# A change to a kernel

A Trainium2 kernel in Tile for eight cores. Each change is traced through the code before it is run; then its result is given, and at the end why.

## The inputs

From the reference program:

~~~python
D_MODEL = 1024
BATCH = 1
SEQ = 1024
DEPTH = 2
N_A_LAYERS = DEPTH // 2
N_B_LAYERS = DEPTH - N_A_LAYERS
M_EXPAND = 2
M_D_INNER = M_EXPAND * D_MODEL
M_HEADDIM = 64
M_HEADS = M_D_INNER // M_HEADDIM
M_GROUPS = 4
M_D_STATE = 128
M_D_CONV = 4
M_CHUNK = 128
M_CONV_DIM = M_D_INNER + 2 * M_GROUPS * M_D_STATE
M_IN_DIM = 2 * M_D_INNER + 2 * M_GROUPS * M_D_STATE + M_HEADS
SB_HEAD_DIM = 64
SB_HEADS = D_MODEL // SB_HEAD_DIM
SB_WIDTH = SB_HEADS * SB_HEAD_DIM
SB_BLOCK = 128
EPS = 1e-6
kernel_name = 'yoco_mamba2_stickbreaking_adaln'
_drawn_inputs = setup_float32
def setup_float32(seed: int = 0) -> dict:
    key = jax.random.key(0)
    ks = jax.random.split(key, 24)
    f32 = jnp.float32
    def nrm(k, shape, fan_in, mult=1.0):
        return jax.random.normal(k, shape, f32) * (mult * fan_in ** -0.5)
    def gain(k, shape):
        return 1.0 + 0.05 * jax.random.normal(k, shape, f32)
    def small(k, shape):
        return 0.01 * jax.random.normal(k, shape, f32)
    x = jax.random.normal(ks[0], (BATCH, SEQ, D_MODEL), f32)
    c = jax.random.normal(ks[1], (BATCH, D_MODEL), f32)
    ada_w = nrm(ks[2], (DEPTH, D_MODEL, 3 * D_MODEL), D_MODEL, 0.5)
    ada_b = small(ks[3], (DEPTH, 3 * D_MODEL))
    norm_g = gain(ks[4], (DEPTH, D_MODEL))
    m_in_w = nrm(ks[5], (N_A_LAYERS, D_MODEL, M_IN_DIM), D_MODEL)
    m_conv_w = nrm(ks[6], (N_A_LAYERS, M_D_CONV, M_CONV_DIM), M_D_CONV)
    m_conv_b = small(ks[7], (N_A_LAYERS, M_CONV_DIM))
    dt0 = jnp.exp(jax.random.uniform(ks[8], (N_A_LAYERS, M_HEADS), f32,
                                     np.log(1e-3).astype(np.float32), np.log(1e-1).astype(np.float32)))
    m_dt_bias = dt0 + jnp.log(-jnp.expm1(-dt0))
    m_a_log = jnp.log(jax.random.uniform(ks[9], (N_A_LAYERS, M_HEADS), f32, 1.0, 16.0))
    m_d = 1.0 + 0.1 * jax.random.normal(ks[10], (N_A_LAYERS, M_HEADS), f32)
    m_norm_g = gain(ks[11], (N_A_LAYERS, M_D_INNER))
    m_out_w = nrm(ks[12], (N_A_LAYERS, M_D_INNER, D_MODEL), M_D_INNER)
    kv_ada_w = nrm(ks[13], (D_MODEL, 2 * D_MODEL), D_MODEL, 0.5)
    kv_ada_b = small(ks[14], (2 * D_MODEL,))
    kv_norm_g = gain(ks[15], (D_MODEL,))
    kv_w = nrm(ks[16], (D_MODEL, 2 * SB_WIDTH), D_MODEL)
    sb_in_w = nrm(ks[17], (N_B_LAYERS, D_MODEL, 2 * SB_WIDTH), D_MODEL)
    sb_out_w = nrm(ks[18], (N_B_LAYERS, SB_WIDTH, D_MODEL), SB_WIDTH)
    final_g = gain(ks[19], (D_MODEL,))
    return {'x': x, 'c': c, 'ada_w': ada_w, 'ada_b': ada_b, 'norm_g': norm_g,
            'm_in_w': m_in_w, 'm_conv_w': m_conv_w, 'm_conv_b': m_conv_b,
            'm_dt_bias': m_dt_bias, 'm_a_log': m_a_log, 'm_d': m_d,
            'm_norm_g': m_norm_g, 'm_out_w': m_out_w,
            'kv_ada_w': kv_ada_w, 'kv_ada_b': kv_ada_b, 'kv_norm_g': kv_norm_g, 'kv_w': kv_w,
            'sb_in_w': sb_in_w, 'sb_out_w': sb_out_w, 'final_g': final_g}
def setup_float32(seed=0):
    import zlib
    import numpy as np
    out = dict(_drawn_inputs(seed))
    spreads = {}
    factors = {'ada_b': 4.536,
     'm_conv_b': 8.0,
     'm_d': 2.99,
     'm_norm_g': 3.998,
     'kv_ada_b': 8.0,
     'kv_norm_g': 7.829}
    for name, (base, spread) in spreads.items():
        noise = np.random.default_rng([zlib.crc32(name.encode()), seed]).standard_normal(out[name].shape)
        drawn = base * np.exp(spread * noise) if base else spread * noise
        out[name] = __import__('jax').numpy.asarray(drawn.astype(out[name].dtype))
    for name, factor in factors.items():
        out[name] = (out[name] * factor).astype(out[name].dtype)
    return out
def setup_inputs():
    return {k: jnp.asarray(v).astype(jnp.bfloat16) for k, v in setup_float32(0).items()}
~~~

## The kernel

This version passes the check below. Parts that the changes do not touch are left out, as marked.

~~~python
import itertools
from contextlib import ExitStack
import concourse.bass as bass
from concourse import mybir
from concourse.libnrt import PhysicalAddress
from concourse.replica_groups import get_dma_mask_from_physical, logical_to_physical_core_id
BF = mybir.dt.bfloat16
F32 = mybir.dt.float32
F16 = mybir.dt.float16
ACT = mybir.ActivationFunctionType
ALU = mybir.AluOpType
GROUPS = [list(range(8))]
EPS = 1e-6
NLE = "natural_log_exp_and_others"
SILU = "silu_and_others"
SPLUS = "softplus"
def input_shard_spec():
    eight = ("core_a", "core_b", "hbm")
    return {
        "c": (None, eight),
        "ada_w": (None, eight, None),
        "kv_ada_w": (eight, None),
    }
def kernel(tc, ins, outs):
    with tc.manual_schedule(engines={mybir.EngineType.Activation}):
        body(tc, ins, outs)
def interleave(*gens):
    live = [[g, n] for g, n in gens]
    while live:
        for item in list(live):
            for _ in range(item[1]):
                try:
                    next(item[0])
                except StopIteration:
                    live.remove(item)
                    break
def run(g):
    for _ in g:
        pass
def body(tc, ins, outs):
    nc = tc.nc
    out = outs[0]
    pid = nc.partition_id()
    grp = pid // 2
    V, S, P, T = nc.vector, nc.scalar, nc.gpsimd, nc.tensor
    es = ExitStack()
    with es:
        cst = es.enter_context(tc.sbuf_pool(name="cst", bufs=1))
        ps = es.enter_context(tc.psum_pool(name="ps", bufs=1))
        esa = ExitStack()
        pa = esa.enter_context(tc.sbuf_pool(name="pa", bufs=1))
        def psum(shape, dt=F32, tag="mm"):
            return ps.tile(shape, dt, tag=tag, bufs={"mm": 3, "pac": 2, "aux": 1, "tr": 2}[tag], name=tag)
        def sb(shape, dt=BF, name=None, pool=None):
            return (pool or cst).tile(shape, dt, name=name)
        def tt(o, a, b, op, eng=None):
            return (eng or V).tensor_tensor(out=o, in0=a, in1=b, op=op)
        def act(o, i, f, **kw):
            return S.activation(out=o, in_=i, func=f, **kw)
        def mm(o, l, r, st, sp, **kw):
            return T.matmul(o, l, r, start=st, stop=sp, **kw)
        def exchange(dst, src, nm, repeat=None, rearrange=None):
            with tc.collective(replica_groups=GROUPS, shared_outs=[dst], sems=1, stream=nm) as cc:
                (s,) = cc.sems
                inc = cc.remote_dma_broadcast_einops(dst, src, remote_sem=s, repeat=repeat, rearrange=rearrange)
                cc.wait_inc(s, inc, acquire=[dst])
        def gather_on_rank0(dst, src, nm):
            with tc.collective(replica_groups=GROUPS, shared_outs=[dst], sems=1, stream=nm) as cc:
                (sem,) = cc.sems
                for arm in tc.SwitchCoreId([mybir.EngineType.Pool]):
                    rank = arm.logical % 8
                    phys = [logical_to_physical_core_id(arm.logical - rank + r, arm.node_id_4) for r in range(8)]
                    to = PhysicalAddress.from_phys(phys[0], node_id=arm.node_id_4)
                    masks = [get_dma_mask_from_physical(p, phys[0]) for p in phys]
                    cc.remote_dma(dst[:, rank, :], src, remote_sem=sem, pid=to.pnc, routing_id=to.rid, dma_engine_mask=masks[rank])
                    if rank == 0:
                        cc.wait_inc(sem, sum(bin(m).count("1") for m in masks), acquire=[dst])
        def pair_share(dst, src, nm):
            with tc.collective(replica_groups=GROUPS, shared_outs=[dst], sems=1, stream=nm) as cc:
                (sem,) = cc.sems
                for arm in tc.SwitchCoreId([mybir.EngineType.Pool]):
# ... lines 82 to 84 left out
                    for r in (rank, rank ^ 1):
# ... lines 86 to 88 left out
                        inc += bin(get_dma_mask_from_physical(phys[r], phys[rank])).count("1")
                    cc.wait_inc(sem, inc, acquire=[dst])
        pe = esa.enter_context(tc.sbuf_pool(name="pe", bufs=1))
        ccol = sb([128, 1], BF, "ccol")
        xnat = sb([128, 1024], BF, "xnat", pe)
        adaA = sb([128, 2048], BF, "adaA", pe)
        adaB = sb([128, 6144], BF, "adaB", pa)
        prm = [sb([64, 128], BF, f"prm{i}", pe) for i in range(2)]
        S.dma_start(out=ccol[:], in_=ins["c"].rearrange("a p -> p a"))
        nc.sync.dma_start(out=adaA[:], in_=ins["ada_w"][0, :, 0:2048])
        for q in range(2):
            nc.sync.dma_start(out=xnat[64 * q:64 * q + 64, :], in_=ins["x"][0][bass.ds(pid * 64 + 512 * q, 64), :])
        nc.sync.dma_start(out=prm[0][0:48, :], in_=ins["ada_b"].rearrange("l (a p) -> (l a) p", p=128))
        nc.sync.dma_start(out=prm[0][48:64, :], in_=ins["norm_g"].rearrange("l (a p) -> (l a) p", p=128))
        cwr = ins["m_conv_w"][0]
        bc0 = grp * 128 + (pid % 2) * 512
        conv_cols = [pid * 256, pid * 256 + 128, bc0 + 2048]
        rows = [
            (0, ins["kv_ada_b"].rearrange("(a p) -> a p", p=128), 16),
            (16, ins["kv_norm_g"].rearrange("(a p) -> a p", p=128), 8),
            (24, ins["m_norm_g"].rearrange("l (a p) -> (l a) p", p=128), 16),
            (40, ins["final_g"].rearrange("(a p) -> a p", p=128), 8),
        ] + [(48 + 4 * i, cwr[:, bass.ds(c0, 128)], 4) for i, c0 in enumerate(conv_cols)]
        mw = ins["m_in_w"][0].rearrange("(k p) n -> p k n", p=128)
        wBCD = pa.tile([128, 8, 132], BF, name="wBCD")
        wX = pa.tile([128, 8, 256], BF, name="wX")
        wZ = pa.tile([128, 8, 256], BF, name="wZ")
        nc.sync.dma_start(out=wBCD[:, :, 0:128], in_=mw[:, :, bass.ds(bc0 + 4096, 128)])
        for r0, src, n in rows:
# ... lines 118 to 129 left out
        ident = sb([128, 128], BF, "ident")
        ones = sb([128, 128], BF, "ones")
        nones = sb([128, 128], F16, "nones")
        smask = sb([128, 128], BF, "smask")
        o1024 = sb([128, 128], BF, "o1024")
        o512 = sb([128, 128], BF, "o512")
        triU = sb([128, 128], BF, "triU")
        ntriI = sb([128, 128], F16, "ntriI")
        epsc = sb([128, 1], F32, "epsc")
# ... lines 139 to 143 left out
        P.affine_select(out=ident[:], in_=ones[:], pattern=[[1, 128]], compare_op=ALU.is_equal, fill=0.0, base=0, channel_multiplier=-1)
        P.affine_select(out=triU[:], in_=ones[:], pattern=[[1, 128]], compare_op=ALU.is_ge, fill=0.0, base=0, channel_multiplier=-1)
        ntriU = sb([128, 128], BF, "ntriU")
        P.affine_select(out=ntriU[:], in_=nones[:], pattern=[[1, 128]], compare_op=ALU.is_ge, fill=0.0, base=0, channel_multiplier=-1)
        P.affine_select(out=ntriI[:], in_=nones[:], pattern=[[-1, 128]], compare_op=ALU.is_ge, fill=0.0, base=0, channel_multiplier=1)
        P.memset(smask[:], 0.0)
        P.affine_select(out=smask[:], in_=smask[:], pattern=[[1, 128]], compare_op=ALU.is_gt, fill=-1e30, base=0, channel_multiplier=-1)
        nmask = sb([128, 4, 128], BF, "nmask")
        P.memset(nmask[:], 0.0)
        P.affine_select(out=nmask[:], in_=nmask[:], pattern=[[0, 4], [1, 128]], compare_op=ALU.is_ge, fill=-1e30, base=0, channel_multiplier=-1)
        S.preload_act_table_set(SILU)
        cact = sb([128, 1], BF, "cact")
        act(cact[:], ccol[:], ACT.Silu)
        S.preload_act_table_set(NLE)
        vec = sb([128, 64], F32, "vec")
        pcol = sb([128, 128], F32, "pcol")
        recs = {}
        def ada_part(src, lo, n, nm):
            pt = psum([128, n], F32, "pac")
            for i in range(n):
                mm(pt[:, i:i + 1], src[:, i * 128:(i + 1) * 128], cact[:], True, True)
            part = sb([128, n], F32, "part" + nm)
            V.tensor_copy(out=part[:], in_=pt[:])
            rec = recs[nm] = sb([128, 8, n], F32, "rec" + nm)
            exchange(rec[:], part[:], "ada" + nm, repeat="R p f -> S p R f")
            if nm == "a":
                V.tensor_copy(out=wX[0:1, 0, 0:1], in_=part[0:1, 0:1])
                load_late()
            with tc.high_priority():
                V.tensor_reduce(out=vec[:, lo:lo + n], in_=rec[:].rearrange("p r f -> p f r"), axis=mybir.AxisListType.X, op=ALU.add)
                tt(vec[:, lo:lo + n], vec[:, lo:lo + n], pcol[:, lo:lo + n], ALU.add)
        def warm(n, src):
            pw = psum([128, 512], tag="pac")
            for _ in range(n):
                mm(pw[:], ident[:], src, True, True)
        def mk_gs(scale_lo, g_lo, nm):
            t = sb([128, 8], F32, "gs" + nm)
            V.scalar_tensor_tensor(out=t[:], in0=vec[:, scale_lo:scale_lo + 8], scalar=1.0, in1=pcol[:, g_lo:g_lo + 8], op0=ALU.add, op1=ALU.mult)
            return t
        xT = sb([128, 2, 8, 64], BF, "xT")
        px = psum([128, 8, 128], BF, "aux")
        for j in range(8):
            T.transpose(px[:, j, :], xnat[:, j * 128:(j + 1) * 128], ident[:])
        for q in range(2):
            V.tensor_copy(out=xT[:, q], in_=px[:, :, 64 * q:64 * q + 64])
        def norm_T(src, pool, nm):
            sq = pool.tile([128, 8, 64], BF, name="sq" + nm)
            tt(sq[:], src, src, ALU.mult)
            pm = psum([128, 64], F32, "aux")
            for j in range(8):
                mm(pm[:], o1024[:], sq[:, j, :], j == 0, j == 7)
            r = pool.tile([128, 64], F32, name="r" + nm)
            act(r[:], pm[:], ACT.Ln, bias=epsc[:])
            act(r[:], r[:], ACT.Exp, scale=-0.5)
            return r
        def bc8(r):
            return r[:].unsqueeze(1).broadcast_to([128, 8, 64])
        def gather_T(src, dst, nm):
            for j in range(0, 8, 4):
                exchange(dst[j // 4][:], src[:, j:j + 4, :], f"g{nm}{j}", repeat="R p j t -> S p j R t")
        hA = [[cst.tile([128, 4, 8, 64], BF, name=f"hA{q}{i}") for i in range(2)] for q in range(2)]
        xn = [sb([128, 8, 64], BF, f"xn{q}") for q in range(2)]
        pp = psum([128, 2, 64], BF, "tr")
        T.transpose(pp[:, 0, :], prm[0][:], ident[0:64, 0:64])
        V.tensor_copy(out=pcol[:, 0:48], in_=pp[:, 0, 0:48])
        V.tensor_copy(out=pcol[:, 64:80], in_=pp[:, 0, 48:64])
        for q in range(2):
            r = rx = norm_T(xT[:, q], cst, f"x{q}")
            tt(xn[q][:], xT[:, q], bc8(r), ALU.mult)
        wsrc = sb([128, 512], BF, "wsrc", pe)
        V.memset(wsrc[:], 0.0)
        V.tensor_copy(out=wsrc[0:1, 0:1], in_=rx[0:1, 0:1])
        with tc.high_priority():
            ada_part(adaA, 0, 16, "a")
            gsA = mk_gs(8, 64, "A")
            for q in range(2):
# ... lines 220 to 224 left out
                gather_T(xn[q], hA[q], f"x{q}")
        warm(7, wsrc[:])
        warm(4, xn[0][:].rearrange("p j t -> p (j t)"))
        V.tensor_copy(out=wZ[0:1, 0, 0:1], in_=xn[1][0:1, 7, 0:1])
        nc.sync.dma_start(out=wZ[:], in_=mw[:, :, bass.ds(pid * 256, 256)])
        pp2 = psum([128, 64], BF, "tr")
        T.transpose(pp2[:, 0:60], prm[1][0:60], ident[0:60, 0:60])
        V.tensor_copy(out=pcol[:, 48:64], in_=pp2[:, 0:16])
        V.tensor_copy(out=pcol[:, 80:124], in_=pp2[:, 16:60])
        cwf = pcol[:, 112:124].rearrange("p (i j) -> p i j", i=3)
        def cols(h, k, t0, n):
            return h[k // 4][:, k % 4, t0 // 64:(t0 + n) // 64, :].rearrange("p a t -> p (a t)")
        def gated(t, ap):
            P.tensor_copy(out=t[0:1, 0, 0:1], in_=ap)
        wO = pa.tile([128, 16, 1024], BF, name="wO")
# ... lines 240 to 242 left out
        wG = sb([128, 8, 128], BF, "wG")
        wF = sb([128, 8, 1024], BF, "wF")
        kvw = ins["kv_w"].rearrange("(k p) n -> p k n", p=128)
        sbw = ins["sb_in_w"][0].rearrange("(k p) n -> p k n", p=128)
        adaB6 = adaB[:].rearrange("p (a b) -> p a b", a=6)
        pins = {}
        def after(nm, cond=True):
            return tc.issue_after(pins[nm].ins) if cond else ExitStack()
        def mk_shift(lo, nm):
            t = sb([128, 8], BF, "sh" + nm)
            pins["sh"] = V.tensor_copy(out=t[:], in_=vec[:, lo:lo + 8])
            return t
        def col_bias(pt, w, c0, sh):
            for k in range(8):
                mm(pt, w[:, k, c0:c0 + 128], sh[:, k:k + 1], k == 0, k == 7)
        def row_bias(pt, w, c0, n, sh):
            for k in range(8):
                mm(pt, sh[:, k:k + 1].broadcast_to([128, 128]), w[:, k, c0:c0 + n], k == 0, k == 7)
        dbias = sb([128, 4], F32, "dbias")
        V.tensor_copy(out=dbias[:], in_=dtb)
        aneg = sb([128, 4], F32, "aneg")
        act(aneg[:], alog, ACT.Exp)
        V.tensor_scalar(out=aneg[:], in0=aneg[:], scalar1=-1.0, scalar2=None, op0=ALU.mult)
# ... lines 266 to 270 left out
        V.tensor_copy(out=mng[:], in_=pcol[:, 88:104])
        cbf = sb([128, 3], F32, "cbf")
        V.tensor_copy(out=cbf[:], in_=cb[:])
        tmp = esa.enter_context(tc.sbuf_pool(name="tmp", bufs=2, reuse_waits="tile"))
        dt = sb([128, 8, 4], F32, "dt")
        am = sb([128, 8, 4], BF, "am")
# ... lines 277 to 280 left out
        def dt_stage(q):
# ... lines 282 to 287 left out
            raw = tmp.tile(b, F32, name="raw")
            tt(raw[:], pdt[:], dbias[:].unsqueeze(1).broadcast_to(b), ALU.add)
            yield
            ax = tmp.tile(b, F32, name="ax")
# ... lines 292 to 306 left out
        u = [pa.tile([128, 1028], BF, name=f"u{i}") for i in range(3)]
        for i in range(3):
            V.memset(u[i][:, 0:3], 0.0)
        xbc = [pa.tile([128, 1024], BF, name=f"xbc{i}") for i in range(3)]
        bc = [pa.tile([128, 2, 512], BF, name=f"bc{q}") for q in range(2)]
        sz = pa.tile([128, 8, 256], BF, name="sz")
        wsel = {0: (wX, 0), 1: (wX, 128), 2: (wBCD, 0)}
        accs = {}
        def inproj_xbc(q, order=(2, 0, 1)):
            for i in order:
# ... lines 317 to 322 left out
                acc = tmp.tile([128, 512], F32, name=f"acc{q}{i}", bufs=1)[:]
# ... lines 324 to 329 left out
        def silu_xbc(q, tiles):
            hs = slice(512 * q, 512 * q + 512)
            for i in tiles:
                act(xbc[i][:, hs], accs[q, i], ACT.Silu)
                if i == 2:
                    pair_share(bc[q][:], xbc[i][:, hs], f"bc{q}")
        def z_stage(q):
            for c in range(4):
                pt = psum([128, 256])
                for k in range(8):
                    pins["z"] = mm(pt[:], cols(hA[q], k, c * 128, 128), wZ[:, k, :], k == 0, k == 7)
                if c == 0:
                    yield
                act(sz[:, 4 * q + c, :], pt[:], ACT.Silu)
                if c == 1:
                    yield
        b4 = [128, 4, 128]
        yT = [pa.tile([128, 8, 2, 64], BF, name=f"yT{q}") for q in range(2)]
        state = [None, None]
        sd = {}
        def ssd_a(c):
            ts = slice(c * 128, c * 128 + 128)
            BT, CT = (bc[c // 4][:, i, c % 4 * 128:c % 4 * 128 + 128] for i in range(2))
            pac2 = psum(b4, tag="pac")
            for h in range(4):
                mm(pac2[:, h, :], am[:, c, h:h + 1].broadcast_to([128, 128]), triU[:], h == 0, False, skip_group_check=True)
            mm(pac2[:], ntriU[:], am[:, c, :].unsqueeze(2).broadcast_to(b4), False, False, skip_group_check=True)
            mm(pac2[:], ident[:], nmask[:], False, True, skip_group_check=True)
            psc = psum([128, 128], F32, "aux")
            with after("z", c < 2):
                mm(psc[:], BT, CT, True, True)
            ptr = psum([128, 3, 128], BF, "tr")
            T.transpose(ptr[:, 0, :], xbc[0][:, ts], ident[:])
            T.transpose(ptr[:, 1, :], xbc[1][:, ts], ident[:])
            T.transpose(ptr[:, 2, :], BT, ident[:])
            L = tmp.tile(b4, BF, name="L", bufs=3)
            act(L[:], pac2[:], ACT.Exp)
            sc = tmp.tile([128, 128], BF, name="sc", bufs=3)
            S.copy(sc[:], psc[:])
            xdt = tmp.tile([128, 4, 64], BF, name="xdt", bufs=4)
            with after("sh", c < 2):
                tt(xdt[:], ptr[:, 0:2, :].rearrange("p a (b c) -> p (a b) c", b=2), dt[:, c, :].unsqueeze(2).broadcast_to([128, 4, 64]), ALU.mult)
            Bn = xw = None
            if c < 7:
                Bn = tmp.tile([128, 128], BF, name="Bn", bufs=3)
                S.copy(Bn[:], ptr[:, 2, :])
                xw = tmp.tile([128, 4, 64], BF, name="xw", bufs=3)
                tt(xw[:], xdt[:], wend[:, c, :].unsqueeze(2).broadcast_to([128, 4, 64]), ALU.mult, eng=P)
            sd[c] = [L, sc, xdt, Bn, xw]
        def ssd_b(c):
# ... lines 380 to 389 left out
            if c < 7:
                st2 = tmp.tile([128, 4, 64], BF, name="st", bufs=2)
                S.copy(st2[:], pso[:, 0])
                if c < 6:
                    sdc = tmp.tile([128, 4, 64], BF, name="sdc")
# ... lines 395 to 398 left out
            if c > 0:
                yo = tmp.tile([128, 4, 64], BF, name="yo")
                tt(yo[:], pso[:, 1], eac[:, c, :].unsqueeze(2).broadcast_to([128, 4, 64]), ALU.mult)
            M = tmp.tile(b4, BF, name="M")
# ... lines 403 to 405 left out
        def ssd_c(c):
# ... lines 407 to 413 left out
            for h in range(4):
                mm(py[:, h, :], M[:, h, :], xdt[:, h, :], False, h == 3, skip_group_check=True)
            yn = tmp.tile([128, 256], BF, name="yn")
            tt(yn[:], py[:].rearrange("p a b -> p (a b)"), sz[:, c, :], ALU.mult)
            sd[c] = yn
        def ssd_d(c):
            yn = sd.pop(c)
            q, cc = c // 4, c % 4
            pty = psum([128, 2, 128], BF, "tr")
            for ct in range(2):
                T.transpose(pty[:, ct, :], yn[:, ct * 128:(ct + 1) * 128], ident[:])
            S.copy(yT[q][:, 2 * cc:2 * cc + 2].rearrange("p s a t -> p a s t"), pty[:].rearrange("p a (s t) -> p a s t", s=2))
        def ssd():
            ssd_a(0)
            ssd_a(1)
            ssd_b(0)
            for c in range(8):
                if c < 7:
                    ssd_b(c + 1)
                yield
                if c < 6:
                    ssd_a(c + 2)
                yield
                ssd_c(c)
                if c > 0:
                    ssd_d(c - 1)
                yield
            ssd_d(7)
        yall = [sb([128, 8, 2, 64], BF, f"yall{q}") for q in range(2)]
        x1T = [sb([128, 8, 64], F32, f"x1T{q}") for q in range(2)]
        hB = hA
        rowx = []
        def row_stage(q):
# ... lines 447 to 449 left out
            sq = tmp.tile([128, 4, 4, 64], BF, name="ysq")
            with after("yb", q == 1):
                tt(sq[:], ya, ya, ALU.mult)
            yb = tmp.tile([128, 4, 4, 64], BF, name="yb")
# ... lines 454 to 460 left out
            r = tmp.tile([128, 4, 64], F32, name="yr")
            act(r[:], pm[:], ACT.Ln, bias=epsc[:])
            rb = tmp.tile([128, 4, 64], BF, name="yrb")
# ... lines 464 to 475 left out
            for i, po in enumerate(pos):
                n = 4
                ds = slice(n * i, n * i + n)
                t = tmp.tile([128, n, 64], F32, name="x1m")
# ... lines 480 to 483 left out
            xn = tmp.tile([128, 8, 64], BF, name="xn1")
            tt(xn[:], x1T[q][:], bc8(r), ALU.mult)
            rowx.append(xn[:].rearrange("p j t -> p (j t)"))
            gather_T(xn, hB[q], f"y{q}")
            yield
        def layer2_weights():
            gsK = mk_gs(56, 80, "K")
            shK = mk_shift(48, "K")
            gsQ = mk_gs(32, 72, "Q")
            shQ = mk_shift(24, "Q")
            pb2 = psum([128, 3], F32, "tr")
            for i, (w, sh) in enumerate([(wK, shK), (wQ, shQ), (wG, shQ)]):
                col_bias(pb2[:, i:i + 1], w, 0, sh)
            V.tensor_copy(out=kqb[:], in_=pb2[:])
            pvb = psum([128, 128], F32, "tr")
            row_bias(pvb[:], wV, 0, 128, shK)
            V.tensor_copy(out=vbias[:], in_=pvb[:])
            yield
            for k in range(8):
                for w, gs in ((wK, gsK), (wQ, gsQ)):
                    tc.keep_in_program_order(P.tensor_scalar(out=w[:, k, :], in0=w[:, k, :], scalar1=gs[:, k:k + 1], scalar2=None, op0=ALU.mult))
                yield
            for w, gs in ((wV, gsK), (wG, gsQ)):
                for k in range(8):
                    act(w[:, k, :], w[:, k, :], ACT.Copy, scale=gs[:, k:k + 1])
                yield
        L2 = {"K": wK, "Q": wQ, "V": wV, "G": wG}
        kqb = sb([128, 3], F32, "kqb")
        vbias = sb([128, 128], F32, "vbias")
        kT = sb([128, 2, 1024], BF, "kT")
        for h in range(2):
            P.memset(kT[64 - 64 * h:128 - 64 * h, h, :], 0.0)
        qT = sb([128, 1024], BF, "qT")
        sg = sb([128, 1024], BF, "sg")
        vn = sb([128, 8, 128], BF, "vn")
        def kq_stage(q):
            for nm in "KQ":
                pt = psum([128, 512], tag="pac")
                for k in range(8):
                    mm(pt[:], L2[nm][:, k, :], cols(hB[q], k, 0, 512), k == 0, k == 7)
                hs = slice(q * 512, q * 512 + 512)
                if nm == "K":
                    for h in range(2):
                        hp = slice(64 * h, 64 * h + 64)
                        V.tensor_scalar(out=kT[hp, h, hs], in0=pt[hp], scalar1=kqb[hp, 0:1], scalar2=None, op0=ALU.add)
                else:
                    V.tensor_scalar(out=qT[:, hs], in0=pt[:], scalar1=kqb[:, 1:2], scalar2=0.125, op0=ALU.add, op1=ALU.mult)
                yield
        def g_stage(q):
            pt = psum([128, 512], tag="pac")
            for k in range(8):
                mm(pt[:], L2["G"][:, k, :], cols(hB[q], k, 0, 512), k == 0, k == 7)
            V.tensor_scalar(out=graw[:, q * 512:q * 512 + 512], in0=pt[:], scalar1=kqb[:, 2:3], scalar2=None, op0=ALU.add)
        def g_silu(q):
            hs = slice(q * 512, q * 512 + 512)
            e = at.tile([128, 512], F32, name="ge", bufs=2)
            V.tensor_scalar(out=e[:], in0=graw[:, hs], scalar1=-1.0, scalar2=80.0, op0=ALU.mult, op1=ALU.min)
            act(e[:], e[:], ACT.Exp)
            act(e[:], e[:], ACT.Ln, bias=1.0)
            act(e[:], e[:], ACT.Exp, scale=-1.0)
            tt(sg[:, hs], e[:], graw[:, hs], ALU.mult)
        def v_stage(q):
            for c in range(4):
                pt = psum([128, 128], tag="tr")
                for k in range(8):
                    mm(pt[:], cols(hB[q], k, c * 128, 128), L2["V"][:, k, :], k == 0, k == 7)
                tt(vn[:, 4 * q + c, :], pt[:], vbias[:], ALU.add)
                yield
        sp, SS = {}, {}
        def rng(q, i):
            return max(0, i * 128 - 512 * q)
        def logits(q, i, st_only):
            c0 = rng(q, i)
            pts = []
            for h in range(2):
                pt = psum([128, 512], tag="mm" if st_only else next(banks))
                mm(pt[:, 0:512 - c0], kT[:, h, i * 128:i * 128 + 128], qT[:, 512 * q + c0:512 * q + 512], True, st_only, skip_group_check=True)
                pts.append(pt)
            return pts
        def sp_stage(q, at):
            for i in range(4 * q + 3, -1, -1):
                n = 512 - rng(q, i)
                for h, pt in enumerate(logits(q, i, True)):
                    key = (q, h, i)
                    sp[key] = at.tile([128, n], F16, name=f"sp{q}{h}{i}")
                    act(sp[key][:], pt[:, 0:n], ACT.Softplus)
                    if i >= 4 * q:
                        P.affine_select(out=sp[key][:, 0:128], in_=sp[key][:, 0:128], pattern=[[1, 128]], compare_op=ALU.is_gt, fill=0.0, base=0, channel_multiplier=-1)
                    if i == 4 * q + 3:
                        continue
                    up = (q, h, i + 1)
                    if i == 4 * q + 2:
                        SS[key] = sp[up]
                        continue
                    w1 = 512 - rng(q, i + 1)
                    w2 = SS[up].shape[1]
                    t = at.tile([128, w1], F16, name=f"ss{q}{h}{i}")
                    if w1 > w2:
                        V.tensor_copy(out=t[:, 0:w1 - w2], in_=sp[up][:, 0:w1 - w2])
                    tt(t[:, w1 - w2:], sp[up][:, w1 - w2:], SS[up][:], ALU.add)
                    SS[key] = t
                yield
        og = [sb([128, 8, 64], BF, f"og{q}") for q in range(2)]
        banks = itertools.cycle(["mm", "tr", "mm", "tr", "mm", "aux"])
        def exp_stage(q, at):
            po = [psum([128, 512], F32, "pac"), psum([128, 512], F32, "pac")]
            last = 4 * q + 3
            aa = {}
            def pv(lo, hi):
                for i in range(lo, hi):
                    c0 = rng(q, i)
                    for h in range(2):
                        hp = slice(64 * h, 64 * h + 64)
                        mm(po[h][hp, c0:512], vn[:, i, hp], aa[i, h][:, 0:512 - c0], i == 0, i == last, skip_group_check=True)
            for i in range(last + 1):
                c0 = rng(q, i)
                n = 512 - c0
                for h, pt in enumerate(logits(q, i, False)):
                    key = (q, h, i)
                    a = aa[i, h] = at.tile([128, n], BF, name=f"a{q}{h}{i}")
                    w = SS[key].shape[1] if i < last else 0
                    if i >= 4 * q:
                        mm(pt[:, 0:128], ident[:], smask[:], False, False, skip_group_check=True)
                    mm(pt[:, 0:n], ntriI[:], sp[key][:], False, not w, skip_group_check=True)
                    if w:
                        mm(pt[:, n - w:n], nones[:], SS[key][:], False, True, skip_group_check=True)
                    act(a[:, 0:n], pt[:, 0:n], ACT.Exp)
                if i == 6:
                    pv(0, 4)
                yield
            pv(4 * q, last + 1)
            for h in range(2):
                hp = slice(64 * h, 64 * h + 64)
                tt(og[q][hp].rearrange("p s t -> p (s t)"), po[h][hp, :], sg[hp, q * 512:q * 512 + 512], ALU.mult)
        outr = out[0].rearrange("(q r t) f -> q t r f", q=2, r=8)
        def final_stage(q, at):
            oall = at.tile([128, 8, 64], BF, name=f"oall{q}")
            exchange(oall[:], og[q][:], f"o{q}", rearrange="R p S t -> S p R t")
            yield
            x2 = at.tile([128, 8, 64], BF, name=f"x2{q}")
            pos = [psum([128, 8 // (q + 1), 64]) for _ in range(q + 1)]
            for d in range(8):
                po = pos[d * (q + 1) // 8][:, d % (8 // (q + 1)), :]
                for k in range(8):
                    mm(po, wF[:, k, d * 128:(d + 1) * 128], oall[:, k, :], k == 0, k == 7)
            yield
            ptf = psum([64, 8, 128], BF, "tr")
            for i, po in enumerate(pos):
                n = 8 // (q + 1)
                ds = slice(n * i, n * i + n)
                t = at.tile([128, n, 64], F32, name=f"x2m{q}{i}")
                tt(t[:], po[:], vec[:, 40 + n * i:40 + n * i + n].unsqueeze(2).broadcast_to([128, n, 64]), ALU.mult)
                tt(x2[:, ds, :], t[:], x1T[q][:, ds, :], ALU.add)
                for d in range(n * i, n * i + n):
                    T.transpose(ptf[:, d, :], x2[:, d, :], ident[:])
            yield
            sq = at.tile([64, 1024], BF, name=f"sq{q}")
            ss = at.tile([64, 1], F32, name=f"ssq{q}")
            flat = ptf[:].rearrange("p a b -> p (a b)")
            act(sq[:], flat, ACT.Square, accum_out=ss[:])
            act(ss[:], ss[:], ACT.Ln, scale=1.0 / 1024, bias=epsc[0:64])
            act(ss[:], ss[:], ACT.Exp, scale=-0.5)
            ob = at.tile([64, 1024], BF, name=f"ob{q}")
            for e in range(2):
                hs = slice(512 * e, 512 * e + 512)
                V.scalar_tensor_tensor(out=ob[:, hs], in0=flat[:, hs], scalar=ss[:], in1=fgB[:, hs], op0=ALU.mult, op1=ALU.mult)
            for e in range(2):
                hs = slice(512 * e, 512 * e + 512)
                gather_on_rank0(fin[q][:, e], ob[:, hs], f"f{q}{e}")
                nc.sync.dma_start(out=outr[q][:, :, hs], in_=fin[q][:, e])
            yield
        def ada_loads():
            ready = hA[1][1][0:1, 0, 0, 0:1]
            for i in (0, 1, 4):
                gated(adaB6[:, i:i + 1, :], ready)
            nc.sync.dma_start(out=adaB[:, 0:1024], in_=ins["ada_w"][0, :, 2048:3072])
            nc.sync.dma_start(out=adaB[:, 1024:4096], in_=ins["ada_w"][1])
            nc.sync.dma_start(out=adaB[:, 4096:6144], in_=ins["kv_ada_w"][:])
        def layer2_loads():
            for t, src in [
                (wK, kvw[:, :, bass.ds(pid * 128, 128)]),
                (wV, kvw[:, :, bass.ds(pid * 128 + 1024, 128)]),
                (wQ, sbw[:, :, bass.ds(pid * 128, 128)]),
                (wG, sbw[:, :, bass.ds(pid * 128 + 1024, 128)]),
            ]:
                gated(t, adaB[0:1, 4096:4097])
                nc.sync.dma_start(out=t[:], in_=src)
        def out_loads():
            for t, src in [
                (wO, ins["m_out_w"][0].rearrange("(k p) n -> p k n", p=128)),
                (wF, ins["sb_out_w"][0].rearrange("(k p) n -> p k n", p=128)),
            ]:
                gated(t, bc[1][0:1, 0, 0:1])
                nc.sync.dma_start(out=t[:], in_=src)
        def steps(g, n):
            for _ in range(n):
                next(g, None)
# ... lines 681 to 685 left out
        PEO = {mybir.EngineType.PE}
# ... lines 687 to 704 left out
        silu_xbc(0, (2,))
        steps(z0, 2)
        silu_xbc(0, (0, 1))
        run(z0)
        silu_xbc(1, (2,))
        steps(z1, 2)
        silu_xbc(1, (0, 1))
        run(z1)
        l2 = layer2_weights()
        steps(l2, 1)
        es2.close()
        out_loads()
        S.preload_act_table_set(NLE)
        g, r0, r1 = ssd(), row_stage(0), row_stage(1)
        for i in range(15):
            steps(g, 1)
            if i % 3 == 0 and i:
                steps(l2, 1)
        steps(r0, 1)
        run(g)
        steps(l2, 4)
        steps(r1, 1)
        steps(r0, 1)
        run(l2)
        steps(r0, 1)
        steps(r1, 1)
        run(r0)
        run(r1)
        run(kq_stage(0))
        esa.close()
        at = es.enter_context(tc.sbuf_pool(name="at", bufs=1, reuse_waits="tile"))
        fin = [at.tile([64, 2, 8, 512], BF, name=f"fin{q}") for q in range(2)]
        graw = at.tile([128, 1024], F32, name="graw")
        fgB = at.tile([64, 1024], BF, name="fgB")
        nc.sync.dma_start(out=fgB[:], in_=ins["final_g"][:].unsqueeze(0).broadcast_to([64, 1024]))
        for q in range(2):
            P.tensor_copy(out=fin[q][0:1, 0, 0, 0:1], in_=hA[1][1][0:1, 0, 0, 0:1])
            nc.sync.dma_start(out=fin[q][:].rearrange("t e r f -> t e (r f)").rearrange("t e (r f) -> t e r f", f=1024), in_=ins["sb_out_w"][0][512 * q:512 * q + 512, :].rearrange("(t e r) f -> t e r f", e=2, r=4))
        S.preload_act_table_set(SPLUS)
        run(sp_stage(0, at))
        run(kq_stage(1))
        run(sp_stage(1, at))
        for q in range(2):
            run(v_stage(q))
            g_stage(q)
        S.preload_act_table_set(NLE)
        x0, x1, f0, f1 = exp_stage(0, at), exp_stage(1, at), final_stage(0, at), final_stage(1, at)
        steps(x0, 2)
        g_silu(0)
        run(x0)
        steps(f0, 1)
        steps(x1, 2)
        g_silu(1)
        run(x1)
        steps(f1, 1)
        steps(f0, 2)
        steps(f1, 1)
        run(f0)
        run(f1)
~~~

## The check

Each version is built for the chip and then run in the instruction-level simulator with its race detector on. The run must end, and the outputs must be finite and agree with the reference within bounds. A version can fail by a data race, a semaphore race, a deadlock, NaN or inf, wrong values, a read of memory that it has not written, or a refusal by the build. The simulator fills memory that was never written with NaN and refuses most reads of bytes that still belong to an earlier tile. Tile gives a tile its slot at its first write; tiles of one tag take their slots in the order in which the code first writes them, while other ready work may be reordered; a deadlock over slots is found when the kernel is built.

## Change 1, to the kernel above

~~~diff
--- before.py
+++ after.py
@@ -96,8 +96,8 @@
         prm = [sb([64, 128], BF, f"prm{i}", pe) for i in range(2)]
         S.dma_start(out=ccol[:], in_=ins["c"].rearrange("a p -> p a"))
         nc.sync.dma_start(out=adaA[:], in_=ins["ada_w"][0, :, 0:2048])
-        for q in range(2):
-            nc.sync.dma_start(out=xnat[64 * q:64 * q + 64, :], in_=ins["x"][0][bass.ds(pid * 64 + 512 * q, 64), :])
+        for s in range(4):
+            nc.sync.dma_start(out=xnat[32 * s:32 * s + 32, :], in_=ins["x"][0][bass.ds(pid * 32 + 256 * s, 32), :])
         nc.sync.dma_start(out=prm[0][0:48, :], in_=ins["ada_b"].rearrange("l (a p) -> (l a) p", p=128))
         nc.sync.dma_start(out=prm[0][48:64, :], in_=ins["norm_g"].rearrange("l (a p) -> (l a) p", p=128))
         cwr = ins["m_conv_w"][0]
@@ -158,6 +158,7 @@
         vec = sb([128, 64], F32, "vec")
         pcol = sb([128, 128], F32, "pcol")
         recs = {}
+        pins = {}
         def ada_part(src, lo, n, nm):
             pt = psum([128, n], F32, "pac")
             for i in range(n):
@@ -172,10 +173,10 @@
             with tc.high_priority():
                 V.tensor_reduce(out=vec[:, lo:lo + n], in_=rec[:].rearrange("p r f -> p f r"), axis=mybir.AxisListType.X, op=ALU.add)
                 tt(vec[:, lo:lo + n], vec[:, lo:lo + n], pcol[:, lo:lo + n], ALU.add)
-        def warm(n, src):
-            pw = psum([128, 512], tag="pac")
+        def warm(n, src, tag="pac"):
+            pw = psum([128, 512], tag=tag)
             for _ in range(n):
-                mm(pw[:], ident[:], src, True, True)
+                pins["w"] = mm(pw[:], ident[:], src, True, True)
         def mk_gs(scale_lo, g_lo, nm):
             t = sb([128, 8], F32, "gs" + nm)
             V.scalar_tensor_tensor(out=t[:], in0=vec[:, scale_lo:scale_lo + 8], scalar=1.0, in1=pcol[:, g_lo:g_lo + 8], op0=ALU.add, op1=ALU.mult)
@@ -200,8 +201,8 @@
             return r[:].unsqueeze(1).broadcast_to([128, 8, 64])
         def gather_T(src, dst, nm):
             for j in range(0, 8, 4):
-                exchange(dst[j // 4][:], src[:, j:j + 4, :], f"g{nm}{j}", repeat="R p j t -> S p j R t")
-        hA = [[cst.tile([128, 4, 8, 64], BF, name=f"hA{q}{i}") for i in range(2)] for q in range(2)]
+                exchange(dst[j // 4][:], src[:, j:j + 4, :].rearrange("p j (s t) -> p j s t", s=2), f"g{nm}{j}", repeat="R p j s t -> S p j s R t")
+        hA = [[cst.tile([128, 4, 2, 8, 32], BF, name=f"hA{q}{i}") for i in range(2)] for q in range(2)]
         xn = [sb([128, 8, 64], BF, f"xn{q}") for q in range(2)]
         pp = psum([128, 2, 64], BF, "tr")
         T.transpose(pp[:, 0, :], prm[0][:], ident[0:64, 0:64])
@@ -233,7 +234,7 @@
         V.tensor_copy(out=pcol[:, 80:124], in_=pp2[:, 16:60])
         cwf = pcol[:, 112:124].rearrange("p (i j) -> p i j", i=3)
         def cols(h, k, t0, n):
-            return h[k // 4][:, k % 4, t0 // 64:(t0 + n) // 64, :].rearrange("p a t -> p (a t)")
+            return h[k // 4][:, k % 4].rearrange("p s r t -> p (s r t)")[:, t0:t0 + n]
         def gated(t, ap):
             P.tensor_copy(out=t[0:1, 0, 0:1], in_=ap)
         wO = pa.tile([128, 16, 1024], BF, name="wO")
@@ -245,7 +246,6 @@
         kvw = ins["kv_w"].rearrange("(k p) n -> p k n", p=128)
         sbw = ins["sb_in_w"][0].rearrange("(k p) n -> p k n", p=128)
         adaB6 = adaB[:].rearrange("p (a b) -> p a b", a=6)
-        pins = {}
         def after(nm, cond=True):
             return tc.issue_after(pins[nm].ins) if cond else ExitStack()
         def mk_shift(lo, nm):
@@ -337,7 +337,7 @@
             for c in range(4):
                 pt = psum([128, 256])
                 for k in range(8):
-                    pins["z"] = mm(pt[:], cols(hA[q], k, c * 128, 128), wZ[:, k, :], k == 0, k == 7)
+                    mm(pt[:], cols(hA[q], k, c * 128, 128), wZ[:, k, :], k == 0, k == 7)
                 if c == 0:
                     yield
                 act(sz[:, 4 * q + c, :], pt[:], ACT.Silu)
@@ -351,17 +351,19 @@
             ts = slice(c * 128, c * 128 + 128)
             BT, CT = (bc[c // 4][:, i, c % 4 * 128:c % 4 * 128 + 128] for i in range(2))
             pac2 = psum(b4, tag="pac")
-            for h in range(4):
-                mm(pac2[:, h, :], am[:, c, h:h + 1].broadcast_to([128, 128]), triU[:], h == 0, False, skip_group_check=True)
+            with after("l2", c == 2):
+                for h in range(4):
+                    mm(pac2[:, h, :], am[:, c, h:h + 1].broadcast_to([128, 128]), triU[:], h == 0, False, skip_group_check=True)
             mm(pac2[:], ntriU[:], am[:, c, :].unsqueeze(2).broadcast_to(b4), False, False, skip_group_check=True)
             mm(pac2[:], ident[:], nmask[:], False, True, skip_group_check=True)
             psc = psum([128, 128], F32, "aux")
-            with after("z", c < 2):
+            with after("l2", c < 2):
                 mm(psc[:], BT, CT, True, True)
             ptr = psum([128, 3, 128], BF, "tr")
-            T.transpose(ptr[:, 0, :], xbc[0][:, ts], ident[:])
-            T.transpose(ptr[:, 1, :], xbc[1][:, ts], ident[:])
-            T.transpose(ptr[:, 2, :], BT, ident[:])
+            with after("l2", c < 2):
+                T.transpose(ptr[:, 0, :], xbc[0][:, ts], ident[:])
+                T.transpose(ptr[:, 1, :], xbc[1][:, ts], ident[:])
+                T.transpose(ptr[:, 2, :], BT, ident[:])
             L = tmp.tile(b4, BF, name="L", bufs=3)
             act(L[:], pac2[:], ACT.Exp)
             sc = tmp.tile([128, 128], BF, name="sc", bufs=3)
@@ -422,7 +424,8 @@
             pty = psum([128, 2, 128], BF, "tr")
             for ct in range(2):
                 T.transpose(pty[:, ct, :], yn[:, ct * 128:(ct + 1) * 128], ident[:])
-            S.copy(yT[q][:, 2 * cc:2 * cc + 2].rearrange("p s a t -> p a s t"), pty[:].rearrange("p a (s t) -> p a s t", s=2))
+            s0, r0 = cc // 2, 4 * (cc % 2)
+            S.copy(yT[q][:, r0:r0 + 4, :, 32 * s0:32 * s0 + 32].rearrange("p r a t -> p a r t"), pty[:].rearrange("p a (r t) -> p a r t", r=4))
         def ssd():
             ssd_a(0)
             ssd_a(1)
@@ -491,12 +494,13 @@
             shK = mk_shift(48, "K")
             gsQ = mk_gs(32, 72, "Q")
             shQ = mk_shift(24, "Q")
-            pb2 = psum([128, 3], F32, "tr")
+            pb2 = psum([128, 3], F32)
             for i, (w, sh) in enumerate([(wK, shK), (wQ, shQ), (wG, shQ)]):
                 col_bias(pb2[:, i:i + 1], w, 0, sh)
             V.tensor_copy(out=kqb[:], in_=pb2[:])
-            pvb = psum([128, 128], F32, "tr")
+            pvb = psum([128, 128], F32)
             row_bias(pvb[:], wV, 0, 128, shK)
+            warm(4, wsrc[:], "aux")
             V.tensor_copy(out=vbias[:], in_=pvb[:])
             yield
             for k in range(8):
@@ -583,7 +587,6 @@
                     tt(t[:, w1 - w2:], sp[up][:, w1 - w2:], SS[up][:], ALU.add)
                     SS[key] = t
                 yield
-        og = [sb([128, 8, 64], BF, f"og{q}") for q in range(2)]
         banks = itertools.cycle(["mm", "tr", "mm", "tr", "mm", "aux"])
         def exp_stage(q, at):
             po = [psum([128, 512], F32, "pac"), psum([128, 512], F32, "pac")]
@@ -614,46 +617,91 @@
             pv(4 * q, last + 1)
             for h in range(2):
                 hp = slice(64 * h, 64 * h + 64)
-                tt(og[q][hp].rearrange("p s t -> p (s t)"), po[h][hp, :], sg[hp, q * 512:q * 512 + 512], ALU.mult)
-        outr = out[0].rearrange("(q r t) f -> q t r f", q=2, r=8)
-        def final_stage(q, at):
-            oall = at.tile([128, 8, 64], BF, name=f"oall{q}")
-            exchange(oall[:], og[q][:], f"o{q}", rearrange="R p S t -> S p R t")
-            yield
-            x2 = at.tile([128, 8, 64], BF, name=f"x2{q}")
-            pos = [psum([128, 8 // (q + 1), 64]) for _ in range(q + 1)]
+                tt(og[0][hp].rearrange("p r (s t) -> p s r t", s=2), po[h][hp, :].rearrange("p (s r t) -> p s r t", s=2, r=8),
+                   sg[hp, 0:512].rearrange("p (s r t) -> p s r t", s=2, r=8), ALU.mult)
+        def exp_quarter(s0, at):
+            po = [psum([128, 256], F32, "pac"), psum([128, 256], F32, "pac")]
+            last = 5 + 2 * s0
+            aa = {}
+            lo = 256 * s0
+            def pv(i0, i1):
+                for i in range(i0, i1):
+                    x0, a = aa[i]
+                    for h in range(2):
+                        hp = slice(64 * h, 64 * h + 64)
+                        mm(po[h][hp, x0:256], vn[:, i, hp], a[:, h, :], i == 0, i == last, skip_group_check=True)
+            for i in range(last + 1):
+                c0 = rng(1, i)
+                x0 = max(0, c0 - lo)
+                n = 256 - x0
+                a = at.tile([128, 2, n], BF, name=f"aq{s0}{i}")
+                aa[i] = (x0, a)
+                pt = psum([128, 2, 256], tag=next(banks))
+                for h in range(2):
+                    mm(pt[:, h, x0:], kT[:, h, i * 128:i * 128 + 128], qT[:, 512 + lo + x0:512 + lo + 256], h == 0, False, skip_group_check=True)
+                for h in range(2):
+                    key = (1, h, i)
+                    if lo + x0 == c0 and i >= 4:
+                        mm(pt[:, h, x0:x0 + 128], ident[:], smask[:], False, False, skip_group_check=True)
+                    c1 = rng(1, i + 1)
+                    x1 = max(0, c1 - lo)
+                    w = i < last and x1 < 256
+                    mm(pt[:, h, x0:], ntriI[:], sp[key][:, lo + x0 - c0:lo + 256 - c0], False, h == 1 and not w, skip_group_check=True)
+                    if w:
+                        mm(pt[:, h, x1:], nones[:], SS[key][:, lo + x1 - c1:lo + 256 - c1], False, h == 1, skip_group_check=True)
+                act(a[:], pt[:, :, x0:], ACT.Exp)
+                if i == 5 + s0:
+                    pv(0, 4)
+                yield
+            pv(4, last + 1)
+            for h in range(2):
+                hp = slice(64 * h, 64 * h + 64)
+                tt(og[1 + s0][hp].rearrange("p r t -> p (r t)"), po[h][hp, :], sg[hp, 512 + lo:512 + lo + 256], ALU.mult)
+        outr = out[0].rearrange("(s r t) f -> s t r f", s=4, r=8)
+        def final_stage(j, at):
+            q, n = min(j, 1), 32 if j else 64
+            ts = slice(32 * (j == 2), 32 * (j == 2) + n)
+            oall = at.tile([128, 8, n], BF, name=f"oall{j}")
+            exchange(oall[:], og[j][:], f"o{j}", rearrange="R p S t -> S p R t")
+            yield
+            pos = [psum([128, 4, n]) for _ in range(2)]
             for d in range(8):
-                po = pos[d * (q + 1) // 8][:, d % (8 // (q + 1)), :]
                 for k in range(8):
-                    mm(po, wF[:, k, d * 128:(d + 1) * 128], oall[:, k, :], k == 0, k == 7)
-            yield
-            ptf = psum([64, 8, 128], BF, "tr")
+                    pins[f"f{j}"] = mm(pos[d // 4][:, d % 4, :], wF[:, k, d * 128:(d + 1) * 128], oall[:, k, :], k == 0, k == 7)
+            yield
+            x2 = at.tile([128, 8, n], BF, name=f"x2{j}")
+            sq = at.tile([128, 8, n], BF, name=f"sq{j}")
+            ptf = psum([n, 8, 128], BF, "tr")
+            pss = psum([n, 1], F32, "aux")
             for i, po in enumerate(pos):
-                n = 8 // (q + 1)
-                ds = slice(n * i, n * i + n)
-                t = at.tile([128, n, 64], F32, name=f"x2m{q}{i}")
-                tt(t[:], po[:], vec[:, 40 + n * i:40 + n * i + n].unsqueeze(2).broadcast_to([128, n, 64]), ALU.mult)
-                tt(x2[:, ds, :], t[:], x1T[q][:, ds, :], ALU.add)
-                for d in range(n * i, n * i + n):
+                ds = slice(4 * i, 4 * i + 4)
+                t = at.tile([128, 4, n], F32, name=f"x2m{j}{i}")
+                tt(t[:], po[:], vec[:, 40 + 4 * i:44 + 4 * i].unsqueeze(2).broadcast_to([128, 4, n]), ALU.mult)
+                tt(x2[:, ds, :], t[:], x1T[q][:, ds, ts], ALU.add)
+                act(sq[:, ds, :], x2[:, ds, :], ACT.Square)
+            with after("f2", j == 1):
+                for d in range(8):
+                    mm(pss[:], sq[:, d, :], ones[:, 0:1], d == 0, d == 7)
+                for d in range(8):
                     T.transpose(ptf[:, d, :], x2[:, d, :], ident[:])
             yield
-            sq = at.tile([64, 1024], BF, name=f"sq{q}")
-            ss = at.tile([64, 1], F32, name=f"ssq{q}")
+            ss = at.tile([n, 1], F32, name=f"ssq{j}")
             flat = ptf[:].rearrange("p a b -> p (a b)")
-            act(sq[:], flat, ACT.Square, accum_out=ss[:])
-            act(ss[:], ss[:], ACT.Ln, scale=1.0 / 1024, bias=epsc[0:64])
+            act(ss[:], pss[:], ACT.Ln, scale=1.0 / 1024, bias=epsc[0:n])
             act(ss[:], ss[:], ACT.Exp, scale=-0.5)
-            ob = at.tile([64, 1024], BF, name=f"ob{q}")
+            ob = at.tile([n, 1024], BF, name=f"ob{j}")
             for e in range(2):
                 hs = slice(512 * e, 512 * e + 512)
-                V.scalar_tensor_tensor(out=ob[:, hs], in0=flat[:, hs], scalar=ss[:], in1=fgB[:, hs], op0=ALU.mult, op1=ALU.mult)
+                V.scalar_tensor_tensor(out=ob[:, hs], in0=flat[:, hs], scalar=ss[:], in1=fgB[0:n, hs], op0=ALU.mult, op1=ALU.mult)
             for e in range(2):
                 hs = slice(512 * e, 512 * e + 512)
-                gather_on_rank0(fin[q][:, e], ob[:, hs], f"f{q}{e}")
-                nc.sync.dma_start(out=outr[q][:, :, hs], in_=fin[q][:, e])
+                gather_on_rank0(fin[j][:, e], ob[:, hs], f"f{j}{e}")
+                for s0 in ((0, 1) if j == 0 else (j + 1,)):
+                    p0 = 32 * s0 if j == 0 else 0
+                    nc.sync.dma_start(out=outr[s0][:, :, hs], in_=fin[j][p0:p0 + 32, e])
             yield
         def ada_loads():
-            ready = hA[1][1][0:1, 0, 0, 0:1]
+            ready = hA[1][1][0:1, 0, 0, 0, 0:1]
             for i in (0, 1, 4):
                 gated(adaB6[:, i:i + 1, :], ready)
             nc.sync.dma_start(out=adaB[:, 0:1024], in_=ins["ada_w"][0, :, 2048:3072])
@@ -712,6 +760,7 @@
         run(z1)
         l2 = layer2_weights()
         steps(l2, 1)
+        pins["l2"] = pins["w"]
         es2.close()
         out_loads()
         S.preload_act_table_set(NLE)
@@ -733,13 +782,16 @@
         run(kq_stage(0))
         esa.close()
         at = es.enter_context(tc.sbuf_pool(name="at", bufs=1, reuse_waits="tile"))
-        fin = [at.tile([64, 2, 8, 512], BF, name=f"fin{q}") for q in range(2)]
+        fin = [at.tile([64 if j == 0 else 32, 2, 8, 512], BF, name=f"fin{j}") for j in range(3)]
+        og = [at.tile([128, 8, 64 if j == 0 else 32], BF, name=f"og{j}") for j in range(3)]
         graw = at.tile([128, 1024], F32, name="graw")
         fgB = at.tile([64, 1024], BF, name="fgB")
         nc.sync.dma_start(out=fgB[:], in_=ins["final_g"][:].unsqueeze(0).broadcast_to([64, 1024]))
-        for q in range(2):
-            P.tensor_copy(out=fin[q][0:1, 0, 0, 0:1], in_=hA[1][1][0:1, 0, 0, 0:1])
-            nc.sync.dma_start(out=fin[q][:].rearrange("t e r f -> t e (r f)").rearrange("t e (r f) -> t e r f", f=1024), in_=ins["sb_out_w"][0][512 * q:512 * q + 512, :].rearrange("(t e r) f -> t e r f", e=2, r=4))
+        for j in range(3):
+            n = fin[j].shape[0]
+            P.tensor_copy(out=fin[j][0:1, 0, 0, 0:1], in_=hA[1][1][0:1, 0, 0, 0, 0:1])
+            nc.sync.dma_start(out=fin[j][:].rearrange("t e r f -> t (e r f)").rearrange("t (k f) -> t k f", f=1024),
+                              in_=ins["sb_out_w"][0][0:8 * n, :].rearrange("(t k) f -> t k f", k=8))
         S.preload_act_table_set(SPLUS)
         run(sp_stage(0, at))
         run(kq_stage(1))
@@ -748,16 +800,24 @@
             run(v_stage(q))
             g_stage(q)
         S.preload_act_table_set(NLE)
-        x0, x1, f0, f1 = exp_stage(0, at), exp_stage(1, at), final_stage(0, at), final_stage(1, at)
+        x0, xA, xB = exp_stage(0, at), exp_quarter(0, at), exp_quarter(1, at)
+        f0, fA, fB = (final_stage(j, at) for j in range(3))
         steps(x0, 2)
         g_silu(0)
         run(x0)
         steps(f0, 1)
-        steps(x1, 2)
+        steps(xA, 2)
         g_silu(1)
-        run(x1)
-        steps(f1, 1)
-        steps(f0, 2)
-        steps(f1, 1)
+        run(xA)
+        steps(fA, 1)
+        steps(f0, 1)
+        steps(xB, 3)
+        steps(f0, 1)
+        steps(xB, 1)
         run(f0)
-        run(f1)
+        run(xB)
+        steps(fB, 1)
+        steps(fA, 1)
+        steps(fB, 1)
+        run(fA)
+        run(fB)
~~~

### Trace

1. Hunks in order.
 - x load: four 32-row DMAs into `xnat`, tokens pid*32 + 256*s.
 - `pins` moves up; `warm` gains a tag and records `pins["w"]`.
 - `gather_T`/`hA`: tiles become [128,4,2,8,32]; `cols` flattens s r t.
 - `z_stage` drops `pins["z"]`; `ssd_a` waits on "l2" instead.
 - `ssd_d` writes `yT` by rank and quarter.
 - `layer2_weights`: `pb2`, `pvb` move from tag tr to mm; a `warm(4)` is added in aux.
 - `exp_stage` writes `og[0]`; `exp_quarter` is new, one tile per step from `banks`.
 - `final_stage(j)`: three pieces, two mm tiles each, plus `ptf` (tr) and a new `pss` (aux).
 - `at`: three `fin`, three `og`; the closing step schedule is rewritten.

2. Does the token layout stay consistent? `xnat` row 32s+t holds token 256s+32*pid+t. `xT[:, q]` takes rows 64q to 64q+63, so s = 2q and 2q+1. The gather puts (s,R,t) in order, giving position 256s+32R+t within half q, which is the natural order that `cols` slices with `[:, t0:t0 + n]`. For chunk cc=3, `ssd_d` has s0=1, r0=4; tokens 384..511 are s=1, R=4..7, t=0..31, and the copy writes `yT[q][:, 4:8, :, 32:64]`. The residual in `xT` has the same local order. `row_stage` is partly left out, so only its printed call to `gather_T` is checked.

3. Is `wsrc` alive when `layer2_weights` warms? It sits in `pe`, entered in `esa`; `esa.close()` comes after `run(kq_stage(0))`. It was filled whole by `V.memset(wsrc[:], 0.0)`. `warm` sets `pins["w"]` inside `steps(l2, 1)`, and `pins["l2"] = pins["w"]` follows before `ssd()` is stepped. The edges point from later PE work to an earlier PE matmul. The aux tile is never read, so its slot frees after four matmuls and `psc` can follow. This closes.

4. Space in `at`: does the third `fin` overflow? `fin` 3*16384 = 49152, `og` 2048, `sp` and `SS` 31744, the exp tiles 18432, `graw` 4096, `fgB` 2048, `ge` 4096, `oall` 2048, `x2` 2048, `x2m` 4096, `sq` 2048, `ob` 6144: about 128000 bytes. The printed `cst` tiles come to about 72000. The Trainium skill's SBUF page gives about 208 KiB usable, so room remains. `fin` is filled by the DMA of 8*n rows: n partitions by 8*1024 elements, the full width.

5. `exp_quarter` arithmetic. For s0=0, i=0..5: x0=0 up to i=4, 128 at i=5. For s0=1, i=6 gives x0=0, i=7 gives 128. The SS slice at i=3, s0=0: c1=0, x1=0, columns 0..255 of a 512-wide tile. At i=4, c1=128, SS width 384, columns 0..127 go to pt columns 128..255. At i=5, s0=0, x1=256, so w is false and the stop lands on h=1. Only h=0's first matmul starts the bank, so one clear serves both halves; h=1's untouched columns are overwritten as the PSUM page of the Trainium skill states. The group with i=0 spans all 256 columns. Values close.

6. mm slots at the end: fA takes two, fB two, with three bufs. fB's second tile needs fA's first released, which only the vector `tt(t[:], po[:], ...)` must do, and that depends on fA's matmuls alone. The `after("f2", j == 1)` edge holds fA's `pss` matmuls and transposes, not those `tt`s. No cycle there.

7. Aux slots while f0 and xB are interleaved. Tag aux has one buffer. Which tile does each `next(banks)` draw? `exp_stage(0)` runs i=0..3 with two heads: draws 0 to 7. `sp_stage` passes st_only=True and draws none. `run(xA)` completes six steps (`last = 5`): draws 8 to 13. `steps(xB, 3)` takes i=0,1,2: draws 14, 15, 16. The following `steps(xB, 1)` takes i=3: draw 17, and 17 mod 6 = 5, which is "aux".

8. What holds aux then? Between those two xB calls `steps(f0, 1)` is f0's third step: it computes x2 and squares and writes `pss` by `mm(pss[:], sq[:, d, :], ones[:, 0:1], ...)`. It yields before `act(ss[:], pss[:], ACT.Ln, ...)`, the only reader of `pss`. That Ln is issued by `run(f0)`, which stands after `steps(xB, 1)`. `pss` is first written earlier in code than xB's i=3 tile, so it takes the slot first, and that tile must wait for Ln.

9. Can Ln run before xB's i=3 Exp? `kernel` opens `tc.manual_schedule(engines={mybir.EngineType.Activation})`, so the activation engine keeps code order: f0's Squares, then `act(a[:], pt[:, :, x0:], ACT.Exp)` for xB i=3, then f0's Ln. The Trainium skill's PSUM page also calls the ScalarE queue strict FIFO. Exp needs pt's matmuls; pt needs the aux slot; the slot needs Ln; Ln stands behind Exp. The cycle is closed on every schedule, as PE and vector reordering cannot change the tag order or the activation order.

10. Could an unseen draw shift the cycle? `banks` is created after `sp_stage`'s definition, and the printed users are `logits` and `exp_quarter`; the final sequence is printed in full. The earlier `psc` and `pm` aux users are finished by then. The old `final_stage` had no aux tile, so this conflict is new.

11. Weighing: layout, masks, liveness and mm slots close; the aux cycle between f0's `pss` and draw 17 is certain if activation order is code order. The forecast is a deadlock over a PSUM slot, likely found when the kernel is built.

Verdict before the run: it deadlocks (chance of passing: 7 in 100).

### Result

The version deadlocked.

~~~text
concourse.bass_interp.DeadlockException: Deadlock detected!
Tile aux_5248 (needed by I-5249, InstMatmult from kernel.py::61) is waiting for a slot of tag 'aux' (without tag= or offset=, a tile's tag is its name) of pool 'ps' (bufs=1); all of that tag's slots are held by aux_5222.
Tile tr_6464 (needed by I-6465, InstMatmult from kernel.py::61) is waiting for a slot of tag 'tr' (without tag= or offset=, a tile's tag is its name) of pool 'ps' (bufs=2); all of that tag's slots are held by tr_5221, tr_6436.
If the tiles on a line above must be live at the same time, raise bufs= for their tag or give some of them another tag.
Core 0, ins I-5250, InstMatmult from kernel.py::61 deadlocked waiting for instruction I-5249, InstMatmult from kernel.py::61 to start in instruction I-5250
Core 0, ins I-5251, InstMatmult from kernel.py::61 deadlocked waiting for instruction I-5249, InstMatmult from kernel.py::61 to start in instruction I-5251
Core 0, ins I-5255, InstActivation from kernel.py::59 deadlocked waiting for instruction I-5252, InstMatmult from concourse/kerne
~~~

## Trying a fix

Step 9 found it: `aux_5222` is f0's `pss`, and `aux_5248`, needed by I-5249, is xB's i=3 tile, draw 17. The message is cut after I-5255. A repair must keep draw 17 off "aux"; reordering `banks` does so and leaves the closing schedule whole.

~~~diff
--- before.py
+++ after.py
@@ -588,5 +588,5 @@
                     SS[key] = t
                 yield
-        banks = itertools.cycle(["mm", "tr", "mm", "tr", "mm", "aux"])
+        banks = itertools.cycle(["mm", "tr", "mm", "aux", "mm", "tr"])
         def exp_stage(q, at):
             po = [psum([128, 512], F32, "pac"), psum([128, 512], F32, "pac")]
~~~

Aux now falls on draws 3, 9, 15 and 21. Draw 15 is read by an Exp before `pss` is written, and draw 21 follows the Ln. Draw 17 takes "tr": f0's `ptf` holds one slot, and draw 13's Exp has freed the other. Draw 19 follows draw 17's Exp. The mm positions and space totals stay. A fault hidden behind the deadlock, in the last gathers or the values, is the main risk. Chance of passing: 85 in 100.

The patched version passed the check.

The run confirms that moving the aux draws cures the cycle, without another ordering edge; the patched version was not run on a chip. The cause's "A repair must keep draw 17 off "aux"" is false: issuing f0's Ln before xB's i=3 step, or giving `pss` the tag "mm" or "tr", would also break the cycle. The change and its closing schedule stay whole. Draw 21 took "tr" before the patch and now takes aux, after `run(f0)`, so the cure depends on the draw count.

## Why change 1 failed

A tile holds its slot until its last use, and tiles of one tag are first written in code order. The activation engine keeps code order too, so the Ln that frees the one slot may not stand behind an Exp that needs it. The rule comes from the code and the slot message. Before the change `final_stage` took no aux tile, and each aux draw was freed by its own Exp.

The build stops while the instructions are being ordered, so no program exists and nothing reaches a chip.

The trace in hindsight. The forecast was right. Steps 7 to 9 decided it, and recounted, they hold. Step 4 is false in "The printed `cst` tiles come to about 72000": the printed ones come to about 67400, and `wK`, `wV` and `wQ`, whose lines are left out, come on top. The 128000 bytes of `at` recount correctly. Step 10's statement that earlier `pm` users are finished rests partly on the left-out `row_stage`. No second fault was named. The patched version's pass settles the space and layout doubts, as those lines are the same there, and the mm-slot doubt, as the mm draws keep their places.

To carry over. When a new PSUM tile takes a one-buffer tag that a cycled tag list also hands out, count the draws to the step interleaved before the tile's last reader, and check whether that reader stands behind the new user on an engine held to code order.
